# A change to a kernel

A Trainium2 kernel in raw Bass. Each change is traced through the code before it is run; then its result is given, and at the end why.

## The inputs

From the reference program:

~~~python
D_MODEL = 1024
BATCH = 1
SEQ = 512
DEPTH = 1
N_GROUPS = 4
GROUP_WIDTH = D_MODEL // N_GROUPS
HEAD_DIM = 64
GROUP_HEADS = GROUP_WIDTH // HEAD_DIM
CONV_CH = GROUP_WIDTH
CONV_WIDTH = 3
NSA_HEADS = GROUP_HEADS
CMP_LEN = 32
CMP_STRIDE = 16
SLC_LEN = 64
N_SLC = 16
WINDOW = 512
CMP_HIDDEN = GROUP_WIDTH
MLA_HEADS = GROUP_HEADS
Q_LORA = 3 * GROUP_WIDTH // 4
KV_LORA = GROUP_WIDTH // 2
NOPE_DIM = HEAD_DIM
ROPE_DIM = HEAD_DIM // 2
V_DIM = HEAD_DIM
ROPE_THETA = 10000.0
SB_HEADS = GROUP_HEADS
N_BUCKETS = 32
MAX_DISTANCE = 128
D_FF = 4 * D_MODEL
Q_BLOCK = 128
EPS = 1e-6
A_SIZES = [CONV_CH] * 3
NSA_SIZES = [NSA_HEADS * HEAD_DIM] + [HEAD_DIM] * 6 + [3 * NSA_HEADS]
MLA_SIZES = [Q_LORA, KV_LORA, ROPE_DIM]
SB_SIZES = [SB_HEADS * HEAD_DIM] * 3
IN_SIZES = A_SIZES + NSA_SIZES + MLA_SIZES + SB_SIZES
IN_COLS = sum(IN_SIZES)
f32 = jnp.float32
RET_HEADS = 4
RET_DK = 128
RET_DV = 256
RET_CHUNK = 128
GLA_HEADS = 4
GLA_DK = 128
GLA_DV = 256
GLA_RANK = 16
def setup_inputs(seed=0):
    out = dict(first_inputs(seed))
    for name, value in second_inputs(seed + 1).items():
        if name != "x":
            out[name + "_2"] = value
    return out
def setup_inputs(seed=0):
    import zlib
    import numpy as np
    out = dict(_drawn_inputs(seed))
    spreads = {}
    factors = {'conv_b': 3.803,
     'nsa_q_norm': 7.627,
     'nsa_k_norm': 7.966,
     'mla_q_a_norm': 5.567,
     'mla_kv_norm': 3.912,
     'mla_q_norm': 6.123,
     'mla_k_norm': 5.59,
     'norm2_w': 2.71,
     'ret_norm_w_2': 28.0,
     'ret_norm_b_2': 64.0,
     'gla_b_alpha_2': 13.322,
     'gla_norm_w_2': 27.656,
     'attn_sinks_2': 45.512,
     'rel_bias': 3.444,
     'out_norm_w': 3.502,
     'norm_mix_pre_2': 4.314,
     'norm_mix_post_2': 8.0,
     'norm_ffn_pre_2': 7.184,
     'norm_ffn_post_2': 8.0}
    for name, (base, spread) in spreads.items():
        noise = np.random.default_rng([zlib.crc32(name.encode()), seed]).standard_normal(out[name].shape)
        drawn = base * np.exp(spread * noise) if base else spread * noise
        out[name] = __import__('jax').numpy.asarray(drawn.astype(out[name].dtype))
    for name, factor in factors.items():
        out[name] = (out[name] * factor).astype(out[name].dtype)
    return out
~~~

## The kernel

This version passes the check below. Parts that the changes do not touch are left out, as marked.

~~~python
from contextlib import ExitStack
import numpy as np
import concourse.bass as bass
from concourse import mybir
ALU = mybir.AluOpType
ACT = mybir.ActivationFunctionType
F32 = mybir.dt.float32
F32R = mybir.dt.float32r
AX = mybir.AxisListType.X
P = 128
T = 512
N_TAB = 2 * T
NT = T // P
D = 1024
KD = D // P
# ... lines 16 to 49 left out
def plan():
# ... lines 51 to 56 left out
    def together(names, src="h"):
# ... lines 58 to 60 left out
        ends = order[first:]
        del order[first:]
        return (lambda k0, k1: ("fmk", tuple(names), src, k0, k1)), ends
    def quarters(name, src="h"):
        def quarter(k):
            if k == 0:
                held.extend(together([name], src))
            order.append(held[0](k, k + 2))
            if k + 2 == KD:
                order.extend(held[1])
        held = []
        return [lambda k=k: quarter(k) for k in range(0, KD, 2)]
    def tm(name, ns, cols):
        return [lambda s=s: lin((name, "s", s), "tm", 1, name, cols, s, ns) for s in range(ns)]
    def sqs(key, n):
        return [("sq", key, c) for c in range(n)] + [("sq_parts", key)] * (key in IN_PARTS)
    def attention(pairs, lags=(0, 1, 2, 3)):
        n, steps = len(pairs), []
        for i in range(n + lags[-1]):
            for lag, stage in zip(lags, ("att_scores", "att_norm", "att_turn", "att_pv")):
                if 0 <= i - lag < n:
                    steps.append((stage, pairs[i - lag]))
        return steps
    def weave(main, filler):
        n, turned = 0, False
        for i, step in enumerate(main):
            put(step)
            turned |= step[0] == "att_turn"
            if step[0] == "att_pv" and step[1][0][0] in ("slc", "win") and main[i + 1:] and main[i + 1][0] == "att_scores":
                continue
            while n < len(filler) and n * len(main) < (i + 1) * len(filler):
                if turned and not callable(filler[n]) and filler[n][0] == "sb_scores" and step[0] in ("att_scores", "att_norm"):
                    break
                put(filler[n])
                n += 1
        for step in filler[n:]:
            put(step)
    def put(step):
        if callable(step):
            step()
        else:
            order.append(step)
    def F(name, src="h"):
        return lambda: fm(name, src)
    def run(steps):
        for step in steps:
            put(step)
    def down(name, nk, key):
        slots[name] = (sum(n for _, n in slots.values()), KD * nk // 8)
        for o in range(KD):
            order.append(("down", name, nk, o))
            if name in (("down1", LAST1), ("down2", LAST2)):
                steps = [("u", "pre_u", o)] * (key == "pre") + [("sq", key, o)]
                run(reversed(steps) if o == KD - 1 else steps)
                run([("sq_parts", key)] * (o == KD - 1 and key == "pre"))
    for c in range(KD + 3):
        run([("u", "n1", c)] * (c < KD) + [("sq", "n1", c - 3)] * (c >= 3))
    part, ends = together(("kvc", "ksw"))
    run([("fmk", ("kvc",), "h", 0, 4, "hi"), ("fmk", ("ksw",), "h", 0, 4, "hi"),
         ("fmk", ("kvc", "ksw"), "h", 0, 4, "lo"), part(4, KD)])
    def U(kv, s):
        return lambda: lin(("cmp", kv, s), "cmp_up", 1, kv, s)
# ... lines 123 to 130 stand in the diff
         F("sk1"), U(1, 2), U(1, 3), v1[0], v1[1], v1[2], ("cmp_turn_h", 0), v1[3]])
    filler = []
    for h in range(NH):
        lin4 = quarters((("ac", 0), ("au", 0), ("ab", 0), ("ac", 1))[h])
        filler += [("mla_qk", h), ("sq", ("mk", h), 0)] + lin4[:2] + [("sq", ("mq", h), 0), ("mla_rope_q", h),
                   ("norm", ("mk", h))] + lin4[2:] + [("norm", ("mq", h)), ("mla_scale", h)]
    def halves(kind, pair, qt):
        return tuple((kind, 2 * pair + hf, qt) for hf in range(2))
    first = attention([halves(kind, pair, qt) for pair in range(2) for qt in range(NT) for kind in ("slc", "win")])
    run([("cmp_down", 0), ("sq", "kcmp", 0), ("cmp_bias", 0), ("mla_v", 0)] + filler[:3] + [("norm", "kcmp"),
        ("cmp_apply", 0)] + filler[3:9] + [("cmp_scores", 0)] + filler[11:13] + first[0:1] + filler[13:14] + filler[9:10] + first[1:2] +
        filler[14:15] + [("cmp_turn", 0)] + first[2:3] + filler[15:16] + first[3:6] + filler[10:11] + filler[16:17] +
        filler[18:19] + filler[17:18])
    weave(first[6:], filler[19:])
    tiles = [(pair, kt) for pair in range(2) for kt in reversed(range(NT))]
    sbs = []
    for n in range(len(tiles) + 2):
        if n < len(tiles):
            sbs.append(("sb_scores",) + tiles[n])
        if n >= 2 and (n - 2) % NT == NT - 1:
            sbs.append(("sb_pv", tiles[n - 2][0]))
        if 1 <= n <= len(tiles):
            sbs.append(("sb_exp",) + tiles[n - 1])
    cut = len(sbs) - 7
    conv = quarters(("au", 1)) + quarters(("ab", 1))
    mixed = []
    for n in range(4):
        mixed += sbs[n:n + 1] + conv[2 * n:2 * n + 2]
    mixed += sbs[4:5] + sqs(("y", 0), 2) + sbs[5:6] + [("norm", ("y", 0))] + sqs(("y", 1), 2) + sbs[6:7]
    mixed += [("y_out", 0), ("norm", ("y", 1))] + sbs[7:8] + [("y_out", 1)] + sbs[8:cut]
    weave(attention([halves("mla", pair, qt) for pair in range(2) for qt in range(NT)]), mixed)
    order.append(("x_again", 0))
    def wout(cs, k0, k1):
        return ("fmk", tuple(("wout", c) for c in cs), "h", k0, k1)
    _, ends = together([("wout", c) for c in range(4)])
# ... lines 166 to 172 stand in the diff
    part, ends = together([("up1", 0, 0)])
    run([("use_h", "n2"), part(0, KD), ("norm", "n2"), ("st_norm", "n2")] + ends)
    for step in [step for step in order if step[0] == "sb_scores"]:
        at = order.index(step)
        end = order.index(("sb_exp",) + step[1:])
        scores = [n for n in range(at, end) if order[n][0] == "att_scores"]
        norms = [n for n in range(scores[0], end) if order[n][0] == "att_norm"] if scores else []
        order.insert((norms or scores or [at])[0] + 1, ("sb_soft",) + step[1:])
        order.insert(at + 1, ("sb_log",) + step[1:])
    def behind(step, moved):
        for m in moved:
            order.remove(m)
        at = order.index(step) + 1
        order[at:at] = moved
    behind(("sb_scores", 0, 0), [("att_pv", halves("mla", 0, 3)), ("att_turn", halves("mla", 1, 0)), ("sb_log", 0, 0)])
    behind(("sb_log", 1, 3), [("norm", ("y", 1))])
    behind(("sb_scores", 0, 3), [("att_pv", halves("win", 1, 3)), ("sb_log", 0, 3)])
    behind(("att_norm", halves("mla", 1, 1)), [("att_norm", halves("mla", 1, 2))])
    behind(("att_pv", halves("mla", 1, 0)), [("att_scores", halves("mla", 1, 3)), ("y_out", 0)])
    behind(("att_turn", halves("mla", 1, 1)), [("sq", ("y", 1), 0), ("sq", ("y", 1), 1)])
    behind(("sb_exp", 0, 1), [("norm", ("y", 0))])
# ... lines 194 to 199 stand in the diff
            run([("st_" + what, "n2") for what, at in (("sum", 1), ("split", N_ALONE - 1), ("x", N_ALONE - 1)) if c == at])
        for c in range(0, PARTS1[n], 2) if n else ():
            lin(("pair", n, c), "pair", 2)
        down(("down1", n), PARTS1[n], "pre")
        if n < LAST1:
            order.insert(len(order) - 2, ("st_pre", ("pair", n + 1, 0)))
    def branch(b, after_gates=(), whole=lambda name, src="h": [F(name, src)]):
        steps = whole(("gate", b, 0)) + whole(("gate", b, 1)) + list(after_gates)
        for m in range(KD):
            steps += whole(("br", b, m), "o")
            if m + 2 < KD:
                steps += whole(("gate", b, m + 2))
        return steps
    part, ends = together([("rq", 0)])
    run([("use_h", "pre_u"), part(0, KD), ("norm", "pre"), ("apply_h", "pre", "pre")] + ends)
    run([F(("rk", 0)), F(("rq", 1)), ("use_h", "pre")] + tm(("rv", 0), 4, 512))
    for h in range(4):
        run([("ret_scores", h, jt) for jt in range(NT)])
        if h:
            put(("ret_out", h - 1))
        run([F(("rg", h, 0)), ("ret_pv", h), F(("rg", h, 1))])
        if h < 3:
            run(sqs(("ret", h), 2) + ([F(("rq", h + 1))] if h else []) + [F(("rk", h + 1)), ("norm", ("ret", h))])
        if h == 1:
            run(tm(("rv", 1), 4, 512))
    steps = branch(0)
    run(sqs(("ret", 3), 2) + steps[:2] + [("norm", ("ret", 3)), ("ret_out", 3), F("ga"), F(("gq", 0))] +
        steps[2:] + tm(("gv", 0), 4, 512) + [("gla_decay", 0), F(("gk", 0)), ("gla_scale", 0)])
    for h in range(4):
        nxt = (("gq", h + 1), ("gk", h + 1)) if h < 3 else (("gate", 1, 0), ("wq", 0))
        run([F(("gg", h, 0)), F(("gg", h, 1)), ("gla_turn", h), ("gla_states", h)])
        if h < 3:
            put(("gla_decay", h + 1))
        if h:
            put(("gla_split", h - 1))
        run([F(nxt[0]), ("gla_chunks", h)])
        if h == 1:
            run(tm(("gv", 1), 4, 512))
        run(sqs(("gla", h), 2) + [F(nxt[1]), ("norm", ("gla", h))])
        if h < 3:
            put(("gla_scale", h + 1))
        put(("gla_out", h))
    put(("gla_split", 3))
    run([F(("wk", c)) for c in range(2)] + tm("wv", 2, 256))
    filler = branch(1, whole=quarters)[4:]
    for c, at in ((1, 0), (2, 3), (3, 5), (4, 8), (5, 10), (6, 13), (7, 15)):
        filler[4 * at:4 * at] = quarters(("wq", c))
    groups = [(c, g) for c in range(8) for g in range(2)]
    rounds = len(groups) + 2
    for i in range(rounds):
        here = filler[len(filler) * i // rounds:len(filler) * (i + 1) // rounds]
        if i >= 2:
            order.append(("swa_pv",) + groups[i - 2])
        if i < len(groups):
            order.append(("swa_scores",) + groups[i])
        run(here[:1])
        if i < len(groups):
            order.append(("swa_exp",) + groups[i])
        run(here[1:3])
# ... lines 259 to 262 left out
        run(here[3:])
    order.append(("swa_split", 0))
    run(branch(2))
    for c in range(KD - 1):
        run([F(("wout2", c), "m"), ("sq", "post", c)])
    fm(("wout2", KD - 1), "m")
    order[-1] = ("out_end", ("wout2", KD - 1))
    run([("sq", "post", KD - 1), ("norm", "post"), ("res_half", "post", 0, 0), ("res_half", "post", 1, 0),
# ... lines 271 to 273 left out
    for c in range(2, KD):
        run([("residual", "post", c + 1)] * (c + 1 < KD) + [("u", "fpre", c)])
    first, kept, late, freed = ("fg", 0, 0), ("fg", 0, 1), ("fu", 0, 1), ("fu", 0, 0)
    _, ends = together([first, freed, kept, late])
# ... lines 278 to 280 left out
    run(sqs("fpre", KD) + [("use_h", "fpre")] +
        [("fmk", four, "h", k, k + 1, side) for side in ("left", "right") for k in range(2)] +
        [("fmk", (freed, kept, late, first), "h", 2, KD), part(0, KD), third(0, KD), ("norm", "fpre")] +
        ends + end + end_up)
    for n in range(len(PARTS2)):
        for c in range(3, PARTS2[0]) if n == 0 else ():
            fm(("fg", n, c))
            fm(("fu", n, c))
            run([("st_" + what, "fpre") for what in ("norm", "all", "x")] if c == PARTS2[0] - 1 else [])
        for c in range(PARTS2[n]) if n else ():
            lin(("pair2", n, c), "pair", 2)
        down(("down2", n), PARTS2[n], "fpost")
        if n < LAST2:
            order.insert(len(order) - 2, ("st_pre", ("pair2", n + 1, 0)))
    order.append(("norm", "fpost"))
    order.append(("last_add", "fpost"))
    return order, slots
ORDER, SLOTS = plan()
N_SLOTS = sum(n for _, n in SLOTS.values())
WHOLE = [SLOTS[s[1]][0] for s in ORDER if s[0] == "cmp_up"]
EXTRA, FOURTH, LATE = SLOTS[("fg", 0, 0)][0], SLOTS[("wout", 3)][0], SLOTS[("fu", 0, 1)][0]
EARLY = {("wout2", 3): EXTRA, ("wout2", 5): LATE}
SPLIT = [i for i in range(N_SLOTS) if i not in WHOLE and i not in EARLY.values()]
for name, early in EARLY.items():
    SPLIT.insert(SPLIT.index(SLOTS[name][0]), early)
PAIRS = {SLOTS[step[1]][0]: step[1] for step in ORDER if step[0] == "pair"}
PAIR_LIST = list(PAIRS.values())
PHASES = {pre[1]: [p for p in PAIR_LIST if p[:2] == pre[1][:2]] for pre in ORDER if pre[0] == "st_pre"}
PHASE_OF = {p: pre for pre, pairs in PHASES.items() for p in pairs}
PAIRED = {(p[1], p[2] + e) for p in PAIR_LIST if p[0] == "pair" for e in range(2)}
FIRST_PAIR = {p[0]: p for p in reversed(PAIR_LIST)}
RING, BEHIND = {}, {}
def place_weights():
    on, at = [(0, None)] * (2 * SPL), 0
    for n, i in enumerate(SPLIT):
        if i in (EXTRA, FOURTH, LATE) or i - 1 in PAIRS:
            continue
        units = [(PAIRS[i], m) for m in range(7)] if i in PAIRS else [i]
        size = 1 if i in PAIRS else 2
        for m, unit in enumerate(units):
            at = (at + at % size) % (2 * SPL)
            before = max(on[at:at + size], key=lambda x: x[0])[1]
            if before is not None:
                BEHIND[unit] = before
            RING[unit] = at // size
            on[at:at + size] = [(8 * n + m + 1, unit)] * size
            at = (at + size) % (2 * SPL)
place_weights()
RING[EXTRA], RING[FOURTH], RING[LATE] = SPL, SPL + 1, SPL + 2
RAW_AT, RAW_USE, RAW_BEHIND = {}, {}, {}
def place_raw():
    free, users = list(range(RAW)), [[] for _ in range(RAW + 1)]
    for i in SPLIT:
        paired = i in PAIRS or i - 1 in PAIRS
        if paired and RAW not in free:
            free.insert(0, RAW)
        elif not paired and RAW in free:
            free.remove(RAW)
        b = free.pop(0)
        free.append(b)
        if users[b]:
            RAW_BEHIND[i] = users[b][-1]
        users[b].append(i)
        RAW_AT[i], RAW_USE[i] = b, len(users[b])
# ... lines 345 to 351 stand in the diff
    if step[0] in ("tm", "cmp_up") or step[0] == "fm" and step[1] not in TOGETHER:
        LAST_USE[SLOTS[step[1]][0]] = n
    elif step[0] == "fmk" and step[4] == KD:
        for name in step[1]:
            LAST_USE[SLOTS[name][0]] = n
    elif step[0] == "pair":
        LAST_USE.update({(step[1], m): n for m in range(7)})
    elif step[0] == "down":
        for g in range(step[3] * step[2], (step[3] + 1) * step[2]):
            LAST_USE[SLOTS[step[1]][0] + g // 8] = n
ACT_HI = range(SLOTS[("down2", 0)][0] + 3, SLOTS[("pair2", 1, 0)][0])
SOFT_AHEAD, SOFT_LEAD = {}, 6
CONV_AT = {SLOTS[("ab", c)][0] + 2: c for c in range(2)}
LAST_MLA = max(n for n, step in enumerate(ORDER) if step[0] == "att_scores" and step[1][0][0] == "mla")
for n, step in enumerate(ORDER):
    if step[0] == "sb_soft":
        ahead = next(i for i in SPLIT if i in BEHIND and LAST_USE[BEHIND[i]] > n - SOFT_LEAD or
                     i == FOURTH and LAST_MLA > n)
        SOFT_AHEAD.setdefault(ahead, []).append(step[1:])
UNNORMED = ("n1", "n2", "pre_u", "fpre")
FROM_U = (("rq", 0), ("rk", 0), ("rq", 1))
FIRST_LOADS = 2
U_WEIGHT = {"n1": "norm1", "n2": "norm2", "pre_u": "pre", "fpre": "fpre"}
SEMAPHORES = """x_in0 x_in1 x_in2 x_in3 x_back ones_set r_cols mask_in mixer_in kv_in ksw_in kr_in kr_turn kr_again mla_w zeros table_out const_in wqb_in misc_in late_in alibi_in alibi_s bias_in y_out
w_hi wa_hi w_lo slot_used v_chain s_chain sq_s sq_v rstd rstd_used
h_t h_hi hy_hi u_hi h_ready bcast_v gate_v nsa_v sq_hi sq_lo cmpx cmp_s cmp_v att_l att_n att_exp att_p att_tr att_done
lora mla_k mla_q mla_rot sb_sp sb_r sb_lo sb_exp sb_a sb_pe conv_y y_ready p_conv hid_s hid x_ready ret_a ret_done sil
o_ready o_hi m_ready gla_v gla_s gla_kd gla_st gla_a gla_done gla_t prod gate_s merged merged_hl q_s swa_neg swa_m swa_n swa_s swa_p swa_done ft lo_t table last_t last_x last_sum last_f last_r last_c last_l last_y first_hi first_lo
st_h st_t st_xhi st_xlo st_s st_hi st_lo st_pe st_u2 st_q st_c22 hid_p hid_d st_r wq_hi sg prod2 prod_d2 g_right hid_s2 hid_p2""".split()
class Counts:
    def __init__(self, known):
        self.known = known
        self.at = {}
        self.n = {}
        self.sem = {}
    def did(self, name, *key, by=1):
        self.n[name] = self.n.get(name, 0) + by
        assert (name, key) not in self.at, (name, key)
        self.at[(name, key)] = self.n[name]
        return self.sem[name], by
    def after(self, name, *key):
        v = self.at.get((name, key)) or self.known.get((name, key))
        assert v or not self.known, (name, key)
        return self.sem[name], v or 1
def build(nc, a, known):
    ctx = ExitStack()
    with ctx:
        return _program(ctx, nc, a, known)
def _program(ctx, nc, a, known):
    C = Counts(known)
    did, after = C.did, C.after
    for name in SEMAPHORES:
        C.sem[name] = ctx.enter_context(nc.semaphore(name))
    for s in range(RAW + 1):
        C.sem[f"w_landed{s}"] = ctx.enter_context(nc.semaphore(f"w_landed{s}"))
    for s in range(NW):
        C.sem[f"u_landed{s}"] = ctx.enter_context(nc.semaphore(f"u_landed{s}"))
    for b in range(8):
# ... lines 410 to 427 left out
    sq = sb("sq", [P, 2, T])
# ... lines 429 to 435 left out
    r_h = sb("r_h", [P, T])
# ... lines 437 to 461 left out
    def sp_(name, shape, dt=F32):
        return part.enter_context(nc.sbuf_tensor(name, shape, dt))
# ... lines 464 to 467 left out
    cmp_x = sp_("cmp_xt", [P, 2 * 16 * 32])
# ... lines 469 to 581 left out
    def raw(i):
        if RAW_AT[i] == RAW:
            return (w_more if i < SLOTS[("fg", 0, 0)][0] else w_more2)[:]
# ... lines 585 to 603 left out
    KEY_OF = {"pair": "n2", "pair2": "fpre"}
# ... lines 605 to 627 left out
    def gate_free(eng, name):
        n = PAIR_LIST.index(name) - PAIR_LIST.index(FIRST_PAIR["pair2"])
        eng.wait_ge(*gate_low(PAIR_LIST[PAIR_LIST.index(name) - 2]) if n >= 2 else
                    after("hid", "down2", 0, PARTS2[0] - 1))
    def gate_rows(name):
        n = (PAIR_LIST.index(name) - PAIR_LIST.index(FIRST_PAIR["pair2"]) + 1) % 2
# ... lines 634 to 657 left out
    norms = {
        "n1": ([x_sb[:, c] for c in range(KD)], P, T, ones, 1 / D, "eps", [("x", c // 2) for c in range(KD)]),
        "n2": ([x_sb[:, c] for c in range(KD)], P, T, ones, 1 / D, "eps", [ev(("wout", c)) for c in range(KD)]),
# ... lines 661 to 668 left out
        "ksw": ([ks_d], P, T, ones64, 1 / HD, "eps", [ev("ksw")]),
        "nq0": ([nq[:, 0]], P, T, ones64, 1.0, "eps*64", [ev("nq0")]),
        "nq1": ([nq[:, 1]], P, T, ones64, 1.0, "eps*64", [ev("nq1")]),
        "kcmp": ([cmp_k[:, 0, 0:N_CMP]], P, N_CMP, ones64, 1 / HD, "eps", [ev("cmp_k")]),
        "cq": ([cq[:, c] for c in range(2)], P, T, ones, 1 / 192, "eps", [ev("cq0"), ev("cqr")]),
# ... lines 674 to 690 left out
    for step in ORDER:
        if step[0] == "norm":
# ... lines 693 to 697 left out
    for step in ORDER:
        if step[0] == "sq":
# ... lines 700 to 703 left out
    def rstd(key):
# ... lines 705 to 728 left out
    def att(u):
# ... lines 730 to 743 left out
        if kind == "mla":
# ... lines 745 to 770 left out
    def att_row(u):
# ... lines 772 to 774 left out
        return (x_sb if u[0] == "mla" else tmp)[:, r - 4], par[:, NPCOL + 4 * (r - 4):NPCOL + 4 * (r - 4) + 4]
# ... lines 776 to 785 left out
    def _(pe):
# ... lines 787 to 824 left out
        def down_halves(nm, nk, i0):
# ... lines 826 to 846 left out
            def last_square(hf):
                pe.wait_ge(*after("sq_s", "fpost", KD - 1, hf))
                fill(("ms", "fpost", hf), mm(sums[hf], ones[:], sq[:, sq_use[("fpost", KD - 1)] % 2, halves_t[hf]],
# ... lines 850 to 853 left out
        def ms(key, n_src):
# ... lines 855 to 863 left out
            if n_src == 1:
                pe.wait_ge(*after("sq_s", key, 0))
                rhs = sq[0:parts, sq_use[(key, 0)] % 2, 0:cols]
            elif n_src == KD:
# ... lines 868 to 870 left out
                fill(("ms", key), mm(out[:], one[:], sq[:, sq_use[(key, KD - 1)] % 2], False, True))
# ... lines 872 to 889 left out
        seen_h, chunks_seen = "n1", set()
        for step in ORDER:
            stage = step[0]
            if stage == "bias_tables":
# ... lines 894 to 899 left out
            elif stage == "norm" and step[1] not in ("post", "fpost"):
                ms(step[1], len(norms[step[1]][0]))
            elif stage == "out_end":
                name = step[1]
                i = SLOTS[name][0]
# ... lines 905 to 917 left out
                def last_square(hf):
                    pe.wait_ge(*after("sq_s", "post", KD - 1, hf))
                    fill(("ms", "post", hf), mm(sums[hf], ones[:], sq[:, sq_use[("post", KD - 1)] % 2, halves_t[hf]],
# ... lines 921 to 930 left out
            elif stage == "r_cols":
                key = step[1]
                pe.wait_ge(*after("rstd", key))
# ... lines 934 to 941 left out
            elif stage == "y_out":
                seen_h = "y"
            elif stage == "fmk":
                _, names, src, k0, k1, *only = step
                for name in names:
                    if k0 == 0 and only not in (["lo"], ["right"]):
                        slot_ready(SLOTS[name][0])
                        take(name)
                xh, xl = u_of.get(seen_h, lin_src[src]) if src == "h" else lin_src[src]
                if only in (["left"], ["right"]):
                    hf = only == ["right"]
                    side, tail = halves_t[hf], (0,) * (1 - hf)
                    for k in range(k0, k1):
                        wsl = slice(k * P, (k + 1) * P)
                        pe.wait_ge(*after("u_hi", seen_h, k, *tail))
                        for name in names:
                            i = SLOTS[name][0]
# ... lines 959 to 964 left out
                        for name in names:
                            i = SLOTS[name][0]
# ... lines 967 to 971 left out
                for k, some in blocks:
# ... lines 973 to 978 left out
                    for name in some if only != ["lo"] else ():
                        i, loose = SLOTS[name][0], dict(skip_group_check=name in HALVED)
# ... lines 981 to 987 left out
                    if fresh and only != ["hi"]:
                        x_chunk_ready(src, some[0], k)
                        for name in some:
                            i, loose = SLOTS[name][0], dict(skip_group_check=name in HALVED)
# ... lines 992 to 995 left out
            elif stage == "fm" and step[1] not in TOGETHER:
                _, name, src = step
                i = SLOTS[name][0]
# ... lines 999 to 1008 left out
            elif stage == "tm":
                _, slot, name, cols, s, ns = step
                i = SLOTS[slot][0]
# ... lines 1012 to 1070 left out
            elif stage == "down":
                _, name, nk, o = step
                i0 = SLOTS[name][0]
# ... lines 1074 to 1079 left out
                for k in range(nk):
# ... lines 1081 to 1084 left out
                    if o == 0:
                        if name[0] == "down1" and (name[1], k) in PAIRED:
                            pe.wait_ge(*pair_low(name[1], k))
                        elif name[0] == "down2" and name[1]:
                            pe.wait_ge(*gate_low(("pair2", name[1], k)))
# ... lines 1090 to 1100 left out
            elif stage == "cmp_up":
                _, name, kv, s = step
                i = SLOTS[name][0]
# ... lines 1104 to 1109 left out
                for j in range(4):
                    c0 = 512 * kv + 32 * (4 * s + j)
                    last = mm(ps(("cmp_u", kv))[32 * j:32 * j + 32, 0:256], cmp_x[:, c0:c0 + 32],
# ... lines 1113 to 1148 left out
            elif stage == "cmp_scores":
                pe.wait_ge(*after("rstd_used", "kcmp"))
                pe.wait_ge(*after("rstd_used", "nq1"))
# ... lines 1152 to 1168 left out
            elif stage == "att_scores":
                for u in step[1]:
                    if u[0] in ("slc", "win"):
                        pe.wait_ge(*after("rstd_used", "nq1"))
                        pe.wait_ge(C.sem["ksw_in"], 16 * 2)
                    elif u[0] == "mla":
# ... lines 1175 to 1180 left out
            elif stage == "att_turn":
# ... lines 1182 to 1188 left out
            elif stage == "att_pv":
# ... lines 1190 to 1200 left out
                pe.wait_ge(*evacuated({"slc": ("v1", NT - 1), "win": ("v1", NT - 1), "mla": ("mv", 1)}[kind]))
# ... lines 1202 to 1383 left out
    def _(act):
# ... lines 1385 to 1412 left out
        def square(key, c):
# ... lines 1414 to 1429 left out
            act.activation(sq[0:parts, sq_use[(key, c)] % 2, 0:cols], src, ACT.Square)\
               .then_inc(*did("sq_s", key, c))
        def last_half_square(hf):
            act.wait_ge(*after("last_f", hf))
            act.activation(sq[:, sq_use[("fpost", KD - 1)] % 2, halves_t[hf]], ps(last_f + (hf,))[:, 0:T // 2], ACT.Square)\
               .then_inc(*did("sq_s", "fpost", KD - 1, hf))
            act.activation(f_acc[:, KD - 1, halves_t[hf]], ps(last_f + (hf,))[:, 0:T // 2], ACT.Copy).then_inc(*did("last_c", hf))
        def post_square(hf):
            c = KD - 1
            act.wait_ge(*full(("wout2", c, hf)))
            act.activation(sq[:, sq_use[("post", c)] % 2, halves_t[hf]], ps(("wout2", c, hf))[:, 0:T // 2], ACT.Square)\
# ... lines 1441 to 1445 left out
        def post_rstd(hf):
            r_half = rstd("post")[:, halves_t[hf]]
# ... lines 1448 to 1451 left out
            act.activation(r_half, r_half, ACT.Exp, scale=-0.5).then_inc(*did("rstd", "post", hf))
        def norm(key):
# ... lines 1454 to 1463 left out
            if key == "fpost":
                act.wait_ge(*after("rstd_used", ring_order[ring_at[key] - 3]))
                for hf in range(2):
                    r_half = rstd(key)[:, halves_t[hf]]
# ... lines 1468 to 1472 left out
                    act.activation(total, r_half, ACT.Exp, scale=-0.5).then_inc(*did("rstd", key, hf))
# ... lines 1474 to 1477 left out
            if key[0] == "mq":
# ... lines 1479 to 1482 left out
                act.activation(factor, factor, ACT.Exp, scale=-0.5).then_inc(*did("rstd", key))
# ... lines 1484 to 1488 left out
            if key == "n1":
                act.wait_ge(*after("table", "eps"))
            e = EPS_COL[eps]
            act.activation(rstd(key), ps(("ms", key))[0:rows, 0:cols], ACT.Ln, scale=scale,
                           bias=small[0:rows, e, 6:7]).then_inc(*release(("ms", key)))
            act.wait_ge(*evacuated(("ms", key)))
            act.activation(rstd(key), rstd(key), ACT.Exp, scale=-0.5).then_inc(*did("rstd", key))
# ... lines 1496 to 1506 left out
        def raw_hi(name, m):
            b = SLOTS[name][0]
# ... lines 1509 to 1593 left out
        for step in ORDER:
            stage = step[0]
            if stage == "st_norm":
                key = step[1]
                act.wait_ge(*r_bank[key][1])
                act.wait_ge(*after("rstd", key))
# ... lines 1600 to 1625 left out
            if stage == "norm":
                norm(step[1])
# ... lines 1628 to 1631 left out
            elif stage == "bias_tables":
# ... lines 1633 to 1659 left out
            elif stage == "sq":
# ... lines 1661 to 1718 left out
            elif stage == "tm":
# ... lines 1720 to 1726 left out
                for t in range(NT):
                    if name == "v1":
                        if t == 0:
                            act.wait_ge(*evacuated(("r_cols", "n1")))
# ... lines 1731 to 1758 left out
            elif stage == "nsa_apply" and step[1] == "ksw":
                act.wait_ge(*after("rstd_used", "ksw"))
# ... lines 1761 to 1771 left out
            elif stage == "att_scores":
                functions("exp_ln")
                for u in step[1]:
# ... lines 1775 to 1779 left out
                    if "factor" in A:
                        act.wait_ge(*after("rstd", ("mq", u[1])))
# ... lines 1782 to 1785 left out
            elif stage == "att_turn":
# ... lines 1787 to 1912 left out
    def _(dve):
# ... lines 1914 to 1917 left out
        def own(name, *key):
            dve.wait_ge(*after(name, *key))
# ... lines 1920 to 1923 left out
        def squares(key, c):
            srcs, parts, cols, *_ = norms[key]
            if 0 < c < KD - (key not in IN_PARTS):
                own("sq_s", key, c)
                b = [sq[0:parts, sq_use[(key, x)] % 2, 0:cols] for x in (c - 1, c)]
# ... lines 1929 to 1937 left out
        def scaled(key, dst, src, w, parts=P):
            return dve.scalar_tensor_tensor(out=dst, in0=src, scalar=w, in1=rstd(key), op0=ALU.mult, op1=ALU.mult)
# ... lines 1940 to 1949 left out
        def sums(name, which):
            b = SLOTS[name][0]
# ... lines 1952 to 2097 left out
        for step in ORDER:
# ... lines 2099 to 2140 left out
            elif stage == "bias_tables":
# ... lines 2142 to 2144 left out
                    dve.tensor_copy(tab[:, c0:c0 + T], ps(("tab", n))[0:NH, :]).then_inc(*release(("tab", n)))
            elif stage == "sq":
                squares(*step[1:])
                if step[1] == "post" and step[2] < KD - 1:
                    c = step[2]
                    dve.wait_ge(*full(("wout2", c)))
                    own("sq_s", "post", c)
                    dve.tensor_copy(merged[:, c], ps(("wout2", c))[:]).then_inc(*release(("wout2", c)))
            elif stage == "u_half":
                _, key, c, hf = step
                side, tail = halves_t[hf], (0,) * (1 - hf)
                if (c, hf) == (0, 0):
                    h_free(dve, key)
                own("u_hi", key, c, *tail)
                dve.scalar_tensor_tensor(out=u_of[key][1][c][:, side], in0=norms[key][0][c][:, side],
                                         scalar=col(U_WEIGHT[key], c), in1=u_of[key][0][c].bitcast(F32)[:, side],
                                         op0=ALU.mult, op1=ALU.subtract).then_inc(*did("h_ready", key, c, *tail))
            elif stage == "u":
                _, key, c = step
                if c == 0:
                    h_free(dve, key)
                wait_src(dve, norms[key][6][c])
                own("u_hi", key, c)
                dve.scalar_tensor_tensor(out=u_of[key][1][c], in0=norms[key][0][c], scalar=col(U_WEIGHT[key], c),
                                         in1=u_of[key][0][c].bitcast(F32), op0=ALU.mult, op1=ALU.subtract)\
                   .then_inc(*did("h_ready", key, c))
            elif stage == "r_cols":
                key = step[1]
                dve.wait_ge(*full(("r_cols", key)))
                dve.tensor_copy(r_col[:, 0:NT], ps(("r_cols", key))[:, 0:NT]).then_inc(*release(("r_cols", key)))
            elif stage in ("apply_h", "y_out"):
                key = step[1] if stage == "apply_h" else "y"
                if last_h is not None:
                    dve.wait_ge(*full(last_h))
                chunks = range(KD) if stage == "apply_h" else (2 * step[1], 2 * step[1] + 1)
                nk = step[1] if stage == "apply_h" else ("y", step[1])
                def normed(c):
                    src, w = (y[:, c], col("out_norm", c)) if key == "y" else (x_sb[:, c], col(step[2], c))
                    if c - 2 >= chunks[0]:
                        own("h_ready", key, c - 2)
                    event = ("rstd_used", nk) if c == chunks[-1] else ("h_t", key, c)
                    scaled(nk, tmp[:, c % 2], src, w).then_inc(*did(*event))
                    return event
                own("rstd", nk)
                event = normed(chunks[0])
                for c in chunks:
                    t = tmp[:, c % 2]
                    own(*event)
                    if stage == "y_out":
                        dve.tensor_copy(h_hi[:, c], t).then_inc(*did("hy_hi", key, c))
                    if c != chunks[-1]:
                        event = normed(c + 1)
                    own("hy_hi" if stage == "y_out" else "h_hi", key, c)
                    dve.tensor_tensor(h_lo[:, c], t, h_hi[:, c].bitcast(F32), ALU.subtract)\
                       .then_inc(*did("h_ready", key, c))
                own("h_ready", key, chunks[-1])
            elif stage == "fm":
                name, src = step[1], step[2]
                if src == "h":
# ... lines 2204 to 2210 stand in the diff
                    dve.tensor_tensor(att_l[HD:P, 0], ps(name)[HD:P, :], r_h[HD:P], ALU.mult).then_inc(*release(name))
                    dve.wait_ge(*evacuated(name))
# ... lines 2213 to 2218 stand in the diff
                elif name in ("sq0", "sq1"):
                    dve.wait_ge(*full(name))
                    dve.scalar_tensor_tensor(out=s_qk[:, int(name[2])], in0=ps(name)[:], scalar=HD ** -0.5, in1=r_h[:],
                                             op0=ALU.mult, op1=ALU.mult).then_inc(*release(name))
                    dve.wait_ge(*evacuated(name))
                elif name == "cqr":
                    dve.wait_ge(*full(name))
                    own("zeros")
                    dve.tensor_tensor(cq[0:HD, 1], ps(name)[0:HD, :], r_h[0:HD], ALU.mult)
                    dve.tensor_tensor(kr[HD:QKD, 0], ps(name)[HD:QKD, :], r_h[HD:QKD], ALU.mult).then_inc(*release(name))
                    dve.wait_ge(*evacuated(name))
                elif key in ("ac", "au", "ab"):
                    c = name[1]
                    dve.wait_ge(*full(name))
                    v = conv_t[:, 0, 2:2 + T]
                    if key == "ac":
                        if c == 0:
                            chain(dve.memset(conv_t, 0.0))
                        ins = dve.tensor_tensor(conv_t[:, 1, 2:2 + T], ps(name)[:], r_h[:], ALU.mult)
                    elif key == "au":
                        ins = dve.tensor_tensor(v, ps(name)[:], conv_t[:, 1, 2:2 + T], ALU.mult)
                    else:
                        own("conv_y", c)
                        ins = dve.tensor_tensor(y[:, c], ps(name)[:], conv_t[:, 1, 2:2 + T], ALU.mult)
                    ins.then_inc(*release(name))
                    dve.wait_ge(*evacuated(name))
                elif name in FROM_U:
                    dve.wait_ge(*full(name))
                    dve.tensor_tensor((qf if key == "rq" else kf)[:, name[1] % 2], ps(name)[:], rstd("pre"), ALU.mult)\
                       .then_inc(*release(name))
                elif key == "wout":
                    c = name[1]
                    if c == 0:
                        dve.wait_ge(C.sem["x_back"], 16 * 2)
                    dve.wait_ge(*full(name))
                    dve.tensor_tensor(x_sb[:, c], ps(name)[:], x_sb[:, c], ALU.add).then_inc(*release(name))
                elif key == "up1":
                    _, half, c = name
                    n = c
                    if n == 0:
                        own("rstd", "n2")
                    dve.wait_ge(*full(name))
                    dve.scalar_tensor_tensor(out=r1[:, n % 2], in0=ps(name)[:], scalar=0.0, in1=r_h[:], op0=ALU.max,
                                             op1=ALU.mult).then_inc(*release(name))
                    if c:
                        hidden_low(half, c - 1)
                elif key in ("rg", "gg"):
                    _, h, e = name
                    n = sig_at[name]
                    own("gate_s", name)
                    dve.tensor_tensor(silu[:, e], ps(name)[:], sig[:, n % 2], ALU.mult).then_inc(*release(name))
                    dve.wait_ge(*evacuated(name))
                elif key == "br":
                    _, b, m = name
                    n = sig_at[("gate", b, m)]
                    dve.wait_ge(*full(name))
                    dve.wait_ge(*evacuated(("gate", b, m)))
                    t = merged[:, m] if b == 0 else tmp[:, n % 2]
                    ins = dve.tensor_tensor(t, ps(name)[:], sig[:, n % 2], ALU.mult)
# ... lines 2278 to 2283 left out
                elif key == "fg":
                    n = name[2]
                    if n == 0:
                        own("rstd", "fpre")
# ... lines 2288 to 2339 left out
            elif stage == "cmp_x":
# ... lines 2341 to 2346 left out
                t = cmp_x[:, cols].rearrange("p (j n) -> p j n", n=32)
                chain(dve.memset(cmp_x[:, cols], 0.0))
# ... lines 2349 to 2354 left out
            elif stage == "nsa_apply" and step[1] == "ksw":
                own("rstd", "ksw")
                rs = rstd("ksw")
# ... lines 2358 to 2362 left out
                ins.then_inc(*did("rstd_used", "ksw"))
                own("rstd_used", "ksw")
            elif stage == "nsa_apply":
                name = step[1]
                own("rstd", name)
# ... lines 2368 to 2390 left out
            elif stage == "cmp_apply":
                own("rstd", "kcmp")
# ... lines 2393 to 2423 left out
            elif stage == "att_scores":
                for u in step[1]:
# ... lines 2426 to 2435 left out
                    if u == ("mla", 0, 0):
# ... lines 2437 to 2440 left out
                    if "factor" in A:
                        dve.wait_ge(*after("rstd", ("mq", u[1])))
# ... lines 2443 to 2503 left out
            elif stage == "mla_lora":
                own("rstd", "cq")
# ... lines 2506 to 2509 left out
                own("rstd", "ckv")
# ... lines 2511 to 2533 left out
            elif stage == "mla_scale":
                h = step[1]
                own("rstd", ("mk", h))
# ... lines 2537 to 2539 left out
            elif stage == "sb_soft":
# ... lines 2541 to 2561 left out
            elif stage in ("ret_out", "gla_out"):
# ... lines 2563 to 2565 left out
                own("rstd", key)
# ... lines 2567 to 2644 left out
            elif stage == "last_add":
                for hf, chunks in enumerate((range(KD), (0, 1, 4, 2, 5, 3, 6, 7))):
                    side = halves_t[hf]
                    own("rstd", "fpost", hf)
# ... lines 2649 to 2657 left out
            elif stage == "res_half":
                _, key, c, hf = step
                side, tail = halves_t[hf], (0,) * (1 - hf)
                own("rstd", key, hf)
                t = tmp[:, c % 2, side]
                chain(dve.scalar_tensor_tensor(out=t, in0=merged[:, c, side], scalar=col(key, c), in1=rstd(key)[:, side],
# ... lines 2664 to 2666 left out
            elif stage == "residual":
                _, key, c = step
                own("rstd", key, 1)
# ... lines 2670 to 2685 left out
    def _(pool):
# ... lines 2687 to 2710 left out
        def raw_quarter(name, m):
            b = SLOTS[name][0]
# ... lines 2713 to 2735 left out
        for n, i in enumerate(SPLIT):
            if i in PAIRS:
# ... lines 2738 to 2741 left out
                if name[0] == "pair2":
# ... lines 2743 to 2770 left out
            elif i == FOURTH:
                pool.wait_ge(*full(("sc", ("mla", NH - 1, NT - 1))))
            elif i in BEHIND:
                pool.wait_ge(*slot_done[BEHIND[i]])
            if i == SLOTS[("fg", 0, 2)][0]:
# ... lines 2776 to 2783 left out
            size = 256 if n == 0 or i in IN_PIECES else 1024
# ... lines 2785 to 2795 left out
    def _(sp):
# ... lines 2797 to 2816 left out
        for step in loads:
            stage = step[0]
            name = step[1]
            if stage in ("fm", "tm", "cmp_up", "out_end", "pair") or (stage == "down" and step[3] == 0):
                first, count = SLOTS[name]
                early = [EARLY[name]] if name in EARLY else []
                for i in early + [i for i in range(first, first + count) if i not in EARLY.values()]:
# ... lines 2824 to 2841 left out
                    if name == FIRST_PAIR["pair2"]:
# ... lines 2843 to 2845 left out
            if stage == "fm" and name == "cq0":
# ... lines 2847 to 2849 left out
            elif stage == "fm" and name == "cqr":
# ... lines 2851 to 2855 left out
            elif stage == "cmp_up" and name == ("cmp", 1, 1):
                sp.wait_ge(*evacuated("cqr"))
# ... lines 2858 to 2875 left out
        sp.dma_start(a["y"][:, 0:4, left], x_sb[:, 0:4, left]).then_inc(C.sem["y_out"], 16)
        sp.wait_ge(*after("last_sum", 0, 5))
        sp.wait_ge(*after("last_y", KD - 1))
        sp.dma_start(a["y"][:, 4:KD, left], x_sb[:, 4:KD, left]).then_inc(C.sem["y_out"], 16)
        for c in (0, 1, 4, 5, 2, 3, 6, 7):
            sp.wait_ge(*(after("last_x", c) if c < N_PE else
                         after("last_sum", 1, c) if c < KD - 1 else after("x_ready", "fpost", c, 1)))
            sp.dma_start(a["y"][:, c, right], x_sb[:, c, right]).then_inc(C.sem["y_out"], 16)
        sp.wait_ge(C.sem["y_out"], 16 * (KD + 2))
# ... lines 2885 to 2931 left out
def _weights(v):
# ... lines 2933 to 2935 left out
    ab, ac, au, nq, kc, vc, ks, vs, kw, vw, ng, cq, ckv, kr, sq, sk, sv = [
# ... lines 2937 to 2939 left out
    slot = {"kvc": one(np.concatenate([kc, vc], 1)), "ksw": one(np.concatenate([ks, kw], 1)),
            "cq0": one(cq[:, :P]), "cqr": one(np.concatenate([cq[:, P:], kr, zeros(32)], 1)), "ckv": one(ckv)}
    for c in range(2):
        cc = slice(c * P, (c + 1) * P)
        slot.update({f"nq{c}": one(nq[:, cc]), f"sq{c}": one(sq[:, cc]), f"sk{c}": one(sk[:, cc]),
# ... lines 2945 to 2949 left out
    for c, s in enumerate(_fm(v["w_out"][0])):
        slot[("wout", c)] = s
    for half in range(len(PARTS1)):
        first = sum(PARTS1[:half]) * P
        for c in range(PARTS1[half]):
            slot[("up1", half, c)] = one(v["ffn_w1"][0][:, first + c * P:first + (c + 1) * P])
            if ("pair", half, c - 1) in SLOTS:
# ... lines 2957 to 2961 left out
    rq, rk, rv, rg, gq, gk, gv, gg, ga, sq, sk, sv, gate = [w2[:, at[i]:at[i + 1]] for i in range(len(sizes))]
# ... lines 2963 to 2973 left out
    sq = sq.reshape(D, 16, HD)[:, pairs].reshape(D, 1024)
    for c in range(8):
        slot[("wq", c)] = one(sq[:, c * P:(c + 1) * P])
# ... lines 2977 to 2989 left out
    for n in range(len(PARTS2)):
        first = sum(PARTS2[:n]) * P
        for c in range(PARTS2[n]):
# ... lines 2993 to 2995 left out
            slot[("pair2", n, c)] = np.stack([slot[("fu", n, c)], slot[("fg", n, c)]])
# ... lines 2997 to 3001 left out
    return np.concatenate([of(name, n) for name, (_, n) in SLOTS.items()])
# ... lines 3003 to 3054 left out
~~~

## The check

Each version is built for the chip and then run in the instruction-level simulator with its race detector on. The run must end, and the outputs must be finite and agree with the reference within bounds. A version can fail by a data race, a semaphore race, a deadlock, NaN or inf, wrong values, a read of memory that it has not written, or a refusal by the build. The simulator fills memory that was never written with NaN and refuses most reads of bytes that still belong to an earlier tile.

## Change 1, to the kernel above

~~~diff
--- before.py
+++ after.py
@@ -123,8 +123,8 @@
     v1 = tm("v1", 4, 396)
     nq0 = quarters("nq0")
     cqr, sq0 = quarters("cqr"), quarters("sq0")
-    run(nq0[:1] + [("norm", "n1")] + ends + nq0[1:] + [("sq", "ksw", 0), ("cmp_x", 0), ("cmp_x", 1), ("bias_tables", 0), ("norm", "ksw"),
-         ("nsa_apply", "ksw"), F("nq1"), ("sq", "nq0", 0), F("cq0"), ("sq", "nq1", 0), U(0, 0), U(0, 1)] + cqr[:2] +
+    run(nq0[:1] + [("norm", "n1")] + ends[::-1] + nq0[1:] + [("sq", "ksw", 0), ("bias_tables", 0), ("norm", "ksw"),
+         ("nsa_apply", "ksw"), ("cmp_x", 0), ("cmp_x", 1), F("nq1"), ("sq", "nq0", 0), F("cq0"), ("sq", "nq1", 0), U(0, 0), U(0, 1)] + cqr[:2] +
         [("norm", "nq0"), ("nsa_apply", "nq0")] + cqr[2:] + [("norm", "nq1"), ("nsa_apply", "nq1"), ("sq", "cq", 0),
          ("sq", "cq", 1), ("sq_parts", "cq"), F("ckv"), U(0, 2), U(0, 3)] + sq0[:1] + [("norm", "cq"), ("sq", "ckv", 0)] + sq0[1:] +
         [("norm", "ckv"), ("mla_lora", 0), F("sq1"), ("mla_rope_k", 0), U(1, 0), U(1, 1), F("sk0"), ("r_cols", "n1"),
@@ -166,7 +166,7 @@
     run(sbs[cut:cut + 1] + sqs(("y", 2), 2) + sbs[cut + 1:cut + 2] + [wout((0,), 0, 2)] + sbs[cut + 2:cut + 3] + [("norm", ("y", 2))] +
         sbs[cut + 3:cut + 4] + [("y_out", 2), wout((0,), 2, 4)] + sbs[cut + 4:-2])
     run([wout((1, 2), 0, 3), sbs[-2], wout((1, 2), 3, 4), wout((3,), 0, 1), sbs[-1], ("x_again", 1)] + sqs(("y", 3), 2) +
-        [wout((3,), 1, 4), ("norm", ("y", 3)), wout((0, 1, 2), 4, 6), wout((3,), 4, 6), ("y_out", 3), wout((0, 1, 2), 6, KD)])
+        [wout((3,), 1, 4), wout((0,), 4, 5), ("norm", ("y", 3)), wout((0,), 5, 6), wout((1, 2), 4, 6), wout((3,), 4, 6), ("y_out", 3), wout((0, 1, 2), 6, KD)])
     for c in range(KD):
         run([wout((3,), 6, KD)] * (c == 3) + (ends[c:c + 1] or [F(("wout", c))]))
         run([("u", "n2", c), ("sq", "n2", c)] if c < KD - 1 else [("sq", "n2", c), ("u", "n2", c), ("sq_parts", "n2")])
@@ -194,6 +194,10 @@
     behind(("att_norm", halves("mla", 1, 3)), [("y_out", 0)])
     behind(("att_scores", halves("mla", 1, 3)), [("sq", ("y", 1), 0), ("sq", ("y", 1), 1)])
     behind(("sb_exp", 0, 0), [("norm", ("y", 1))])
+    behind(("sb_soft", 1, 3), [("y_out", 0)])
+    behind(("sb_soft", 1, 2), [("y_out", 1)])
+    behind(wout((0,), 2, 4), [("norm", ("y", 2)), ("y_out", 2)])
+    behind(("att_turn", halves("mla", 0, 3)), [("sq", ("y", 0), 0)])
     for n in range(len(PARTS1)):
         for c in range(1, N_ALONE) if n == 0 else ():
             fm(("up1", n, c))
@@ -345,7 +349,7 @@
 place_raw()
 NW = 3
 TOGETHER = {name for step in ORDER if step[0] == "fmk" for name in step[1]}
-IN_PIECES = range(SLOTS["cqr"][0], SLOTS[("pair2", 1, 0)][0])
+IN_PIECES = set(range(SLOTS["cqr"][0], SLOTS[("pair2", 1, 0)][0])) - {SLOTS[("wout", 4)][0]}
 HALVED = {name for step in ORDER if step[0] == "fmk" and step[-1] == "left" for name in step[1]}
 LAST_USE = {}
 for n, step in enumerate(ORDER):
@@ -2204,7 +2208,6 @@
                     last_h = name
                 key = name[0] if isinstance(name, tuple) else name
                 if name == "kvc":
-                    own("rstd", "n1")
                     dve.wait_ge(*full(name))
                     dve.tensor_tensor(kv_raw[0:HD, 0], ps(name)[0:HD, :], r_h[0:HD], ALU.mult)
                     dve.tensor_tensor(kv_raw[HD:P, 1, 0:T - 1], ps(name)[HD:P, 1:T], r_h[HD:P, 1:T], ALU.mult)
@@ -2213,6 +2216,8 @@
                 elif name in ("ksw", "nq0", "nq1", "cq0", "ckv", "sk0", "sk1"):
                     dst = {"ksw": ks_d, "nq0": nq[:, 0], "nq1": nq[:, 1], "cq0": cq[:, 0], "ckv": ckv[:],
                            "sk0": s_qk[:, 2], "sk1": s_qk[:, 3]}[name]
+                    if name == "ksw":
+                        own("rstd", "n1")
                     dve.wait_ge(*full(name))
                     dve.tensor_tensor(dst, ps(name)[:], r_h[:], ALU.mult).then_inc(*release(name))
                     dve.wait_ge(*evacuated(name))
~~~

### Trace

1. The diff, hunk by hunk.
 - Hunk 1: `ends` becomes `ends[::-1]` (fm ksw before fm kvc), and both `cmp_x` steps move behind `nsa_apply ksw`. It touches `r_h`, `ks_d`, `kv_raw`, `att_l`, `cmp_x`.
 - Hunk 2: the wout 0 pass over chunks 4 to 6 is split. Chunk 4 runs before `norm (y,3)`, chunk 5 after it.
 - Hunk 3: four `behind` calls move `y_out 0`, `y_out 1`, `norm`/`y_out 2`, and `sq (y,0) 0`. They touch `h_hi`, `h_lo`, `tmp`, `sq`, and the rstd ring.
 - Hunk 4: `IN_PIECES` becomes a set without the slot of wout 4.
 - Hunks 5 and 6: the wait on `rstd n1` moves from the kvc branch to the ksw branch.

2. Hunks 1, 5 and 6 together. Is `r_h` read before its reciprocal root lands? In `together(("kvc","ksw"))` the ends are fm kvc, fm ksw; reversed they are ksw, kvc. Before `ends` comes only `nq0[:1]`, an fmk of chunks 0 and 1 without ends, then `norm n1`. The first printed VectorE reader of `r_h` is therefore fm ksw, which now does `own("rstd", "n1")` before `dve.tensor_tensor(dst, ps(name)[:], r_h[:], ...)`. fm kvc comes next on the same queue, behind a wait already met, and nothing rewrites `r_h` between. The wait went with the first reader.

3. Does fm on PE notice the reversal? Its branch is `stage == "fm" and step[1] not in TOGETHER`, and both names are in TOGETHER, so PE order is unchanged. VectorE waits `full("ksw")`, releases it, then does the same for kvc. Both matmul groups finish in the fmk steps that precede, so neither full depends on the other's release. `last_h` becomes kvc until fm nq0 overwrites it; that comes before any printed user.

4. `cmp_x` after `nsa_apply ksw`. Who writes what it reads? fm kvc writes `kv_raw[0:HD, 0]` and `kv_raw[HD:P, 1, 0:T-1]` and still comes before. The consumer `U(0, 0)` follows F nq1 and F cq0, both after the new place of `cmp_x 0` and `cmp_x 1`, so `cmp_x` is filled before `cmp_up` reads it in issue order. The kv DMA and the waits inside `cmp_x` are left out, as are the DMA lines for `kv_in` and `ksw_in`. Could VectorE now wait in `nsa_apply ksw` for something only `cmp_x` gives? What it prints waits on is `rstd ksw`, from `sq ksw` and `norm ksw`, which need only `ks_d`. No cycle shows in the printed lines.

5. Hunk 2. PE meets wout 0 chunk 4, which needs `h_ready y 4`, before the mean-square matmul of `(y,3)`. Chunk 4 comes from `y_out 2`, whose chunks are `(2*2, 2*2+1)` = 4 and 5, and that step is earlier even after hunk 3. Per slot the chunks are: wout 0: 0-2, 2-4, 4-5, 5-6, 6-8; wout 1 and 2: 0-3, 3-4, 4-6, 6-8; wout 3: 0-1, 1-4, 4-6, 6-8. All eight appear once each, and `take` still happens only at `k0 == 0`. `LAST_USE` reads only the step with `step[4] == KD`, which is unchanged.

6. Hunk 3 needs the positions. `sbs` by index: s03, s02, e03, s01, e02, s00, e01, s13, e00, s12, pv0, e13, s11, e12, s10, e11, e10, pv1; the length is 18 and `cut` is 11. The mla main list has 32 steps: s7 is 22, n6 23, t5 24, p4 25, n7 26, t6 27, p5 28, t7 29, p6 30, p7 31. The filler has 27 entries if `sqs` of y adds no `sq_parts`. s13 (filler 22) then lands after step 26 or 27, behind the last att_norm; so `scores` is empty and `sb_log`, `sb_soft` follow s13 at once.

7. `y_out 0` behind `sb_soft 1 3`. Its norm was placed behind `sb_exp 0 1`, filler before s13: earlier. Its reader, wout 0 over 0 to 2, comes after the weave: later. `y_out 1` behind `sb_soft 1 2`: `norm (y,1)` sits behind e00, which precedes s12, so the order is right; wout 0 over 2 to 4 comes later still. `y_out 0` also remains ahead of `y_out 1`.

8. `norm (y,2)` and `y_out 2` behind `wout((0,), 2, 4)`. That wout reads chunks 2 and 3 from `y_out 1`, not chunk 4, so it does not wait on what was moved behind it. The new order is e12, s10 with its log and soft, wout 0 2-4, norm y2, y_out 2, e11. `sqs (y,2)` stands before s11, and the next squares, of `(y,3)`, come after pv1, behind the moved mean-square matmul. The list order of `moved` keeps norm before y_out.

9. `sq (y,0) 0` behind `att_turn` of mla 0 3. t3 is main index 16. The filler index of this square is 13: 13*32 = 416 is below (i+1)*27 first at i = 15, so it stood after n4, just before t3. The second square, index 14: 448 is below 459 first at i = 16, just after t3. The move thus gives t3, square 0, square 1: order kept.

10. What if `("y", 0)` is in `IN_PARTS`? With `("y", 1)` in it too, the filler is 29 long and square 1 lands at i = 15, before t3, so square 0 would follow square 1. VectorE's sum for c = 1 reads both slots with `own("sq_s", key, 1)`, and would read an unfilled or stale slot. `IN_PARTS` is left out. Evidence in the passing code: `behind(("att_turn", halves("mla", 1, 1)), [("sq", ("y", 1), 0), ("sq", ("y", 1), 1)])` moves the squares without any `sq_parts`, which in a 29-long filler would fall at i = 22, ahead of them. A list tuned step by step fits the 27-long filler. This points to no parts but does not settle it.

11. Hunk 4. The slot of wout 4 is now converted with `size` 1024 instead of four pieces of 256. Membership works on a set; a use of `.start` or a slice would fail, and none is printed. Whether `slot_ready` reads the same set is in left-out lines; counts through `did` and `after` follow the build's recorded values.

12. `SOFT_AHEAD` and the ring derive from `ORDER`, so they are recomputed. The steps that hunks 1 and 3 move use no weight slot, and `LAST_USE` shifts with `n` by a step or so, which makes a new pool cycle unlikely.

13. Weighing. No printed line breaks an order. The riskiest new access is kvc's read of `r_h`, closed by `own("rstd", "n1")` in the ksw branch issued before it. The remaining doubt is square 0's place in step 10 and the unseen DMA waits around `cmp_x`. The forecast is a pass.

Verdict before the run: it passes the check (chance of passing: 77 in 100).

### Result

The version passed the check. It also gave the right result on a Trainium2 chip.

## Why change 1 passed

A near version read memory that it had not written, or went out of bounds:

~~~text
RuntimeError: Attempt to read data for sbuf tensor r_h (id: 24) accessed memory that's uninitialized
~~~

From that version to this one:

~~~diff
--- before.py
+++ after.py
@@ -2209,5 +2209,4 @@
                 key = name[0] if isinstance(name, tuple) else name
                 if name == "kvc":
-                    own("rstd", "n1")
                     dve.wait_ge(*full(name))
                     dve.tensor_tensor(kv_raw[0:HD, 0], ps(name)[0:HD, :], r_h[0:HD], ALU.mult)
@@ -2218,4 +2217,6 @@
                     dst = {"ksw": ks_d, "nq0": nq[:, 0], "nq1": nq[:, 1], "cq0": cq[:, 0], "ckv": ckv[:],
                            "sk0": s_qk[:, 2], "sk1": s_qk[:, 3]}[name]
+                    if name == "ksw":
+                        own("rstd", "n1")
                     dve.wait_ge(*full(name))
                     dve.tensor_tensor(dst, ps(name)[:], r_h[:], ALU.mult).then_inc(*release(name))
~~~

The fragile place is the first VectorE read of `r_h`. `ends[::-1]` puts the `fm` step of `ksw` ahead of that of `kvc`, and the ksw branch computes `dve.tensor_tensor(dst, ps(name)[:], r_h[:], ALU.mult)`. Its `dve.wait_ge(*full(name))` concerns the matmul result in PSUM; it says nothing about `r_h`. ScalarE signals the finished reciprocal root on the Exp in `norm`, with `.then_inc(*did("rstd", key))`.

In this version `if name == "ksw": own("rstd", "n1")` makes VectorE wait for that signal first. The kvc step follows on the same queue, so its reads need no second wait.

The near version left `own("rstd", "n1")` in the kvc branch, now the second step. Its run stopped with "sbuf tensor r_h ... memory that's uninitialized": a read had overtaken the first write. The message names the buffer, not the instruction. The ksw multiply is the likely reader, since the two versions differ only in where that wait stands. `rstd` is not printed; that it gives `r_h` for `n1` is inferred from the message and these lines.

The deciding rule comes from the code and is backed by the skill page: engines run in parallel and meet only through semaphores. No chip run of the near version is shown.

The trace in hindsight. The forecast was right, and step 2 decided it: it named the first reader and the wait that moved with it.

Step 10's count for a 29-long filler holds, although a later `behind(("att_scores", halves("mla", 1, 3)), ...)` moves both `("y", 1)` squares once more. That `att_scores` step, main step 22, has by then been moved behind `att_pv` of mla 1 0, main step 25, so a parts step put at i = 22 would still stand ahead of the squares. It is evidence about `IN_PARTS`, not proof, as the step says. Step 6's "26 or 27" resolves to 27, because step 26 is an `att_norm` and the `break` holds `sb_scores` back.

Steps 4, 10 and 11 rested on left-out lines, and step 12 on a guess; the pass settles those doubts for this version.

To carry over. When a change reverses two consumers of one SBUF value, find which now reads it first on that engine and check that the wait on the producing engine stands before that read; here the wait on the PSUM result did not cover it.
